# A change to a kernel

A Trainium2 kernel in raw Bass. Each change is traced through the code before it is run; then its result is given, and at the end why.

## The inputs

From the reference program:

~~~python
D_MODEL = 1024
BATCH = 1
SEQ = 512
DEPTH = 2
N_MEM = 256
BLOCK_Q = 128
MIX_WIDTH = D_MODEL
MEM_WIDTH = D_MODEL // 4
MAIN_WIDTH = MIX_WIDTH - MEM_WIDTH
MEM_HEADS = 4
MEM_DIM = MEM_WIDTH // MEM_HEADS
MLA_V = 64
MLA_HEADS = MAIN_WIDTH // MLA_V
MLA_NOPE = 64
MLA_ROPE = 32
MLA_QK = MLA_NOPE + MLA_ROPE
Q_LORA = 384
KV_LORA = 256
ROPE_THETA = 10000.0
MAX_POS_OFFSET = 4096
FOX_DIM = 64
FOX_HEADS = MAIN_WIDTH // FOX_DIM
EPS = 1e-6
N_A = (DEPTH + 1) // 2
N_B = DEPTH // 2
A_IN = Q_LORA + KV_LORA + MLA_ROPE + MEM_WIDTH + MIX_WIDTH
B_IN = 3 * MAIN_WIDTH + FOX_HEADS + MEM_WIDTH + MIX_WIDTH
CHUNK = 64
HGRN_BLOCK = 16
SB_BLOCK = 128
N_EVEN = (DEPTH + 1) // 2
N_ODD = DEPTH // 2
A_HEADS = 4
A_DK = 128
A_DV = 128
A_QK = A_HEADS * A_DK
A_V = A_HEADS * A_DV
B_HEADS = 4
B_HD = 128
B_WIDTH = B_HEADS * B_HD
P_EVEN = 2 * A_QK + 2 * A_V + 3 * B_WIDTH
MIX_EVEN = A_V + B_WIDTH
C_HEADS = 8
C_DQK = 64
C_DV = 128
C_QK = C_HEADS * C_DQK
C_V = C_HEADS * C_DV
def setup_inputs(seed=0):
    out = dict(first_inputs(seed))
    for name, value in second_inputs(seed + 1).items():
        if name != "x":
            out[name + "_2"] = value
    return out
def setup_inputs(seed=0):
    import zlib
    import numpy as np
    out = dict(_drawn_inputs(seed))
    spreads = {}
    factors = {'norm_pre': 2.839,
     'norm_post': 4.898,
     'mem_norm': 8.0,
     'q_norm_a': 6.825,
     'kv_norm_a': 4.431,
     'ada_b_2': 2.892,
     'norm_mix_g_2': 8.0,
     'norm_ffn_g_2': 8.0,
     'hgrn_norm_g_2': 8.0,
     'odd_conv_b_2': 64.0,
     'odd_norm_g_2': 64.0,
     'ffn_conv_b_2': 21.402,
     'final_g_2': 8.195,
     'odd_conv_w_2': 5.505}
    for name, (base, spread) in spreads.items():
        noise = np.random.default_rng([zlib.crc32(name.encode()), seed]).standard_normal(out[name].shape)
        drawn = base * np.exp(spread * noise) if base else spread * noise
        out[name] = jnp.asarray(drawn.astype(out[name].dtype))
    for name, factor in factors.items():
        out[name] = (out[name] * factor).astype(out[name].dtype)
    return out
~~~

## The kernel

This version passes the check below. Parts that the changes do not touch are left out, as marked.

~~~python
from contextlib import ExitStack
import numpy as np
import concourse.bass as bass
from concourse import mybir
P = 128
S = 512
NB = S // P
D = 1024
KT = D // P
M = 256
DEPTH = 2
EPS = 1e-6
# ... lines 13 to 22 left out
HG_HEADS = 4
ML_HEADS = 8
GROUP = 32
RING = 3
SPLIT = 2
# ... lines 28 to 33 stand in the diff
ADA_UNTIL = (18, 24, 36, 48)
ACC = 3
SUMS = 2 * 32
ALU = mybir.AluOpType
ACT = mybir.ActivationFunctionType
# ... lines 39 to 44 left out
WIDE = [S - P * j for j in range(NB)]
OFF = [0, 512, 896, 1152]
# ... lines 47 to 63 left out
for _n, _k in [("mem", 8), ("x_a", 8), ("cq", 3), ("ckv", 2), ("y_a", 8), ("x_b", 8), ("y_b", 8), ("x_even", 8),
               ("y_even", 8), ("u_ffn0", 8), ("x_ffn0", 8), ("ffn0/0", 12), ("ffn0/1", 10), ("u_odd", 8), ("x_odd", 8), ("y_odd", 8),
# ... lines 66 to 91 left out
    before = np.where(t <= s, -1e30, 0.0).astype(np.float32)
    return np.concatenate([c, m.reshape(P, -1), before], axis=1)
def weight_plan(a):
    def k8(name, w, lo, hi):
        v = w.rearrange("(t p) n -> p t n", p=P)
        return [(name, v[:, :, c:min(c + CHUNK, hi)], KT, min(CHUNK, hi - c)) for c in range(lo, hi, CHUNK)]
    def halves(name, w, lo, cols):
        v = w.rearrange("(t p) n -> p t n", p=P)
        return [(name, v[:, t:t + KT // 2, lo:lo + cols], KT // 2, cols) for t in (0, KT // 2)]
    plan = []
    ada = [("ada", c[1], KT, CHUNK) for l in range(DEPTH) for c in k8("ada", a["ada_w_2"][l], 0, 6 * D)]
    def add(chunks, behind=()):
        for n, c in enumerate(chunks):
            plan.append(c)
            for _ in range(behind[n] if n < len(behind) else 0):
                plan.append(ada.pop(0))
# ... lines 108 to 123 left out
    add(k8("in_b.gate", w, gates, gates + CHUNK) + k8("in_b.gate", w, gates + CHUNK, gates + 3 * P))
# ... lines 125 to 129 left out
    for name, lo, behind in (("qa", 0, (0, 1)), ("fa", 512, (1, 1)), ("ia", 1024, (1, 1)), ("qb", 2048, ()), ("kb", 2560, ()),
                          ("vb", 3072, ()), ("ga", 1536, (1, 1))):
        add(halves("even." + name, w, lo, 512) if name == "ia" else k8("even." + name, w, lo, lo + 512), behind)
    add(k8("even_out", a["even_w_out_2"][0], 0, D), (0, 1))
    def ffn(l):
        w = a["ffn_w_in_2"][l]
        v = a["ffn_w_out_2"][l].rearrange("(t p) n -> p t n", p=P)
# ... lines 137 to 143 stand in the diff
                    (0, int(l == 0 and (lo == 0 or c < 3 * CHUNK))))
    ffn(0)
    w = a["odd_w_in_2"][0]
    add(k8("odd.qk", w, 0, 512) + k8("odd.gates", w, 3008, 3088) + k8("odd.qk", w, 512, 1024)
# ... lines 148 to 150 left out
    add(k8("odd_out", a["odd_w_out_2"][0], 0, D))
    ffn(1)
# ... lines 153 to 169 left out
class Engine:
    def __init__(self, eng):
        self.eng, self.seen = eng, {}
    def wait_ge(self, sem, value):
        if self.seen.get(sem.name, 0) < value:
            self.eng.wait_ge(sem, value)
            self.seen[sem.name] = value
class Chain:
    def __init__(self, eng, sem):
        self.eng, self.sem, self.n = eng, sem, 0
    def step(self, ins):
        ins.then_inc(self.sem, 1)
# ... lines 182 to 184 left out
    def link(self, ins):
        self.step(ins)
        self.settle()
def two_block_kernel(nc, a, out):
# ... lines 189 to 192 left out
    with ExitStack() as ctx:
# ... lines 194 to 197 left out
        banks = [ctx.enter_context(nc.psum_tensor(f"bank{n}", [P, S], F32)) for n in range(8)]
        ssq_bank, mod_bank = banks[ROT], banks[ROT + 1]
        x = sb("x", [P, KT, S])
        ring = sb("ring", [P, RING, KT * CHUNK])
# ... lines 202 to 208 left out
        acc = sb("acc", [P, ACC, CHUNK])
        mod = sb("mod", [P, 6 * KT * DEPTH])
# ... lines 211 to 277 left out
        ye = pair("ye", 0, 16, KT, S)
        xf = pair("xf", 0, 16, KT, S)
        shift_acc, shift_cols = at("shift_acc", 114, CHUNK)[:, :], at("shift_cols", 115, 4)[:, :]
        hsp = pair("hsp", 36, 60, 12, S)
# ... lines 282 to 289 left out
        yo = pair("yo", 0, 16, KT, S)
# ... lines 291 to 294 left out
        grow = [at(f"grow{n}", 112 + 2 * n if n < 4 else 101 + 2 * (n - 4), S) for n in range(8)]
# ... lines 296 to 298 left out
        den_sq, head_rs, floors = grow[4][:, 0:P], grow[6][:, 0:P], grow[7][:, 0:P]
# ... lines 300 to 326 left out
        dve_step, act_step = sem("dve_step"), sem("act_step")
# ... lines 328 to 333 left out
        gates_moved, g_log = sem("gates_moved"), sem("gate_log")
        grows_ready, m_ready = sem("gate_rows_ready"), sem("gate_maxima_ready")
# ... lines 336 to 342 left out
        shift_summed, first_scaled, first_biased = sem("shift_product_summed"), sem("first_tiles_scaled"), sem("first_tiles_biased")
        qk_conv, qk_silu, qk_pads, pads = sem("qk_conv"), sem("qk_ready"), sem("qk_pads"), sem("conv_pads")
# ... lines 345 to 352 left out
        tiles, index, chunks, rotation = [], {}, [], []
        released, tile_chunk, mark, shift_at = [], [], {}, {}
# ... lines 355 to 374 left out
        def _(eng):
# ... lines 376 to 419 left out
            def done(ins):
                ins.then_inc(filled, 1)
# ... lines 422 to 454 left out
            def features(key, owner, ws, cols, xs, kts, ready, n=S):
                b = bank(key, owner)
                for k in range(kts):
                    pe.wait_ge(xl_ready, SPLIT_AT[ready] + k + 1)
                    mm = three(b[0:cols.stop - cols.start, 0:n], ws, cols, xs, k, slice(0, n), k == 0, k == kts - 1)
                done(mm)
            def tokens(key, owner, ws, cols, xs, kts, blk, ready):
                b = bank(key, owner)
                pe.wait_ge(xl_ready, SPLIT_AT[ready] + kts)
# ... lines 464 to 508 left out
            def wide(keys, owner, ws, xs, kts, ready, n=S, behind=None):
                bs = [bank(key, owner) for key in keys]
                for k in range(kts):
                    pe.wait_ge(xl_ready, SPLIT_AT[ready] + k + 1)
# ... lines 513 to 535 left out
            def token_group(stage, g, owner, ready, xs, lag, between=None):
                bs = []
                for half in range(2):
                    m, ws = chunk(stage)
                    kts, cols = ws[0].shape[1], ws[0].shape[2]
                    for blk in range(NB):
                        if half == 0:
                            bs.append(bank((stage, g, blk), owner))
                            pe.wait_ge(xl_ready, SPLIT_AT[ready] + kts)
                        else:
                            pe.wait_ge(xl_ready, SPLIT_AT[ready] + 2 * kts)
# ... lines 547 to 690 left out
            def attention(l, projected_last):
# ... lines 692 to 753 left out
                stage, ready = ("out_a", "out_b")[l], ("y_a", "y_b")[l]
                places = {}
                def outputs(c, m, ws, ts, ks):
                    for k in ks:
                        pe.wait_ge(xl_ready, SPLIT_AT[ready] + k + 1)
# ... lines 759 to 797 left out
            def out_first(l):
                stage, ready = ("out_a", "out_b")[l], ("y_a", "y_b")[l]
# ... lines 800 to 867 left out
            def diagonal():
                pe.wait_ge(hg_ready, HG_HEADS)
# ... lines 870 to 873 left out
            def outer(n):
                pe.wait_ge(hx_ready, n + 1)
                for h in range(HG_HEADS):
                    b = bank(("lv", n, h), "dve")
                    X = hx[n % 2]
                    if n == len(HG_LEVELS):
                        pairs = [(slice(0, P), 0, slice(P, 2 * P)), (slice(2 * P, 3 * P), P, slice(3 * P, S))]
                    else:
                        pairs = [(slice(0, P), 0, slice(M, S)), (slice(P, 2 * P), M, slice(M, S))]
# ... lines 883 to 941 left out
            def stick_later_keys(h):
                pe.wait_ge(soft_masked, h + 1)
                for j in range(NB):
# ... lines 945 to 950 left out
                    for i in range(j):
                        nb, c0 = TRI_BANK[i]
                        lo = c0 + (j - i) * P
                        mm = eng.matmul(zs[nb][:, lo:lo + WIDE[j]], nones, src, start=False,
                                        stop=(j == NB - 1), skip_group_check=True)
                mm.then_inc(stick_sums, 1)
            def stick_apply(h):
                b = side(("so", h), "act", ("so", h - 1) if h else ("hs",))
                wait_emptied(pe, ("z", h, 2))
                for j in range(NB):
                    mm = eng.matmul(b[:, j * P:S], vb[:, j, h * P:(h + 1) * P],
                                    stick[:, OFF[j]:OFF[j] + WIDE[j]], start=(j == 0), stop=(j == NB - 1))
                done(mm)
            def head_squares():
                b = side(("hs",), "dve", None)
                pe.wait_ge(hot_set, 2)
                for h in range(HG_HEADS):
                    pe.wait_ge(sq_heads, h + 1)
                    for g in range(NB):
                        mm = eng.matmul(group(b, g), hot(h), hq[:, h, g * P:(g + 1) * P], start=(h == 0),
                                        stop=(h == HG_HEADS - 1), skip_group_check=True)
# ... lines 972 to 986 left out
            for h in range(HG_HEADS - 1):
                recurrent_output(h)
            stick_scores(0)
            recurrent_output(HG_HEADS - 1)
            wait_emptied(pe, ("even.vb", 1, NB - 1))
            for h in range(HG_HEADS):
                if h == HG_HEADS - 1:
                    for g in range(HG_HEADS):
# ... lines 995 to 1000 left out
                if h >= 1:
                    stick_apply(h - 1)
                stick_later_keys(h)
                ada_sums(1)
            def shift_columns(j):
                b = bank(("shift", j), "dve")
                pe.wait_ge(shift_summed, j)
                for t in range(2):
                    mm = eng.matmul(b[:, 2 * t:2 * t + 2], shift_acc[:, t * P:(t + 1) * P], ones[:, 0:2],
                                    start=True, stop=True, skip_group_check=True)
                done(mm)
            def first_chunk(j, stage, ready, last, tmp_last):
# ... lines 1013 to 1016 left out
                for k in range(KT):
                    pe.wait_ge(xl_ready, SPLIT_AT[ready] + k + 1)
                    for t, place in enumerate(places):
                        for i, (a_, b_) in enumerate(((0, 0), (0, 1), (1, 0))):
                            mm = eng.matmul(place[1][:, :], ws[a_][:, k, t * P:(t + 1) * P], us[b_][k],
                                            start=(k == 0 and i == 0), stop=(k == KT - 1 and i == 2))
                        if k == KT - 1:
                            opened_at(place, first_tiles[j][t], "act")
                            done(mm)
                    if k == 1:
                        ssq_summed()
                    if k == 3:
# ... lines 1029 to 1039 stand in the diff
                        bs = [b for _, b in places]
                    else:
                        bs = [bank(stage + (2 * c + t,), "dve") for t in range(2)]
                    k0 = 0
                    for i in range(parts):
                        m, ws = chunk(stage[0])
                        if not places:
                            tile_chunk[-1] = tile_chunk[-2] = m
                        kt = ws[0].shape[1]
                        order = [(k, t) for k in range(kt) for t in range(2)]
                        if c == 3 and i == parts - 1:
                            order.sort(key=lambda kt_: (kt_[1], kt_[0]))
                        for k, t in order:
                            if places and (k, t) == (2, 0):
                                between()
                            pe.wait_ge(xl_ready, SPLIT_AT[ready] + k0 + k + 1)
                            for b in bs[t:t + 1]:
                                first, end = k0 + k == 0, (i == parts - 1 and k == kt - 1)
                                for j, (a_, b_) in enumerate(((0, 0), (0, 1), (1, 0))):
                                    mm = eng.matmul(b[:, :], ws[a_][:, k, t * P:(t + 1) * P], xs[b_][:, k0 + k, :],
                                                    start=(first and j == 0), stop=(end and j == 2))
                                if end and places:
                                    opened_at(places[t], stage + (t,), "dve")
                                if end:
                                    done(mm)
                        k0 += kt
                        if i < parts - 1:
                            mm.then_inc(w_part, 1)
                            counts["part"] += 1
                            chunk_done(m, counts["part"])
                        else:
                            chunk_done(m)
                    if counts["sum"] < 48:
# ... lines 1073 to 1079 stand in the diff
                        for g, owner in (("a", "act"), ("g", "dve")):
                            if (part, t, g) == (0, 0, "a"):
                                first_chunk(2 * l + 1, f"ffn{l}.a", f"u_ffn{l}", *used_up(f"x_ffn{l}", 3 + 2 * l))
                            else:
                                m, ws = chunk(f"ffn{l}.{g}")
                                wide([("f" + g, l, t + i) for i in range(2)], owner, ws, xf, KT, f"x_ffn{l}")
# ... lines 1086 to 1093 stand in the diff
                first_sq = counts["sq"] + KT - 2
                def products(ws, k0, k, t, half, end):
                    pe.wait_ge(xl_ready, SPLIT_AT[ready] + k0 + k + 1)
                    toks = slice(half * M, (half + 1) * M)
                    for j, (a_, b_) in enumerate(((0, 0), (0, 1), (1, 0))):
                        mm = eng.matmul(places[2 * half + t][1][:, 0:M], ws[a_][:, k, t * P:(t + 1) * P],
                                        hsp[b_][:, k0 + k, toks], start=(k0 + k == 0 and j == 0), stop=(end and j == 2))
# ... lines 1101 to 1135 left out
                for half in range(2):
                    for t in range(2):
# ... lines 1138 to 1144 left out
                        tile_chunk[-1] = m
# ... lines 1146 to 1157 left out
            ffn(0)
# ... lines 1159 to 1161 left out
            features(("og_rows",), "act", ws, slice(0, 80), xo, KT, "x_odd")
# ... lines 1163 to 1165 left out
            pe.wait_ge(grows_ready, 1)
# ... lines 1167 to 1187 left out
            def ml_apply(h):
# ... lines 1189 to 1200 left out
                for j in range(NB):
                    for g in range(j, NB):
                        c = OFF[j] + (g - j) * P
                        mm = eng.matmul(group(ssq_bank, g), hot(h), W[:, c:c + P], start=(h == 0 and j == 0),
                                        stop=(h == ML_HEADS - 1 and j == g), skip_group_check=True)
                mm.then_inc(den_summed, 1)
            def ml_squares(h):
                if h == 0:
                    pe.wait_ge(mod_ready, 4)
                pe.wait_ge(sq_heads, HG_HEADS + h + 1)
# ... lines 1211 to 1214 left out
            def ml_scale(h):
                free_at = (odd_y, h + 1) if h < 2 else (xl_ready, SPLIT_AT["y_odd"] + h + 1)
                if h < ROT:
                    b = bank(("yb", h), free_at)
                else:
                    b = opened(("yb", h), free_at, (ssq_bank, mod_bank)[h - ROT])
# ... lines 1221 to 1240 left out
                    ml_squares(h)
                if heads[1] < ML_HEADS - 1:
                    ml_weights(pair + 1)
            og_tile(KT - 1)
# ... lines 1245 to 1251 stand in the diff
        def odd_y_of(h):
            return og[:, h, :] if h < 2 else tiles[index[("yb", h)]][3][:, :]
        def heads_of(columns, heads):
            return columns.rearrange("p (j r) -> p j r", r=GROUP)[:, :, 0:heads]
# ... lines 1256 to 1264 left out
        def transposed(eng, who, l, h, owner):
            for g in (0, 1) if owner == "act" else (2,):
# ... lines 1267 to 1269 left out
                for i in BLOCKS[g]:
# ... lines 1271 to 1275 left out
                    ins = eng.activation(dst, src, ACT.Copy) if owner == "act" else eng.tensor_copy(dst, src)
                ins.then_inc(emptied[owner], 1)
        @block.sync
        def _(eng):
# ... lines 1280 to 1283 left out
            for n, (name, src, kt, cols) in enumerate(plan):
                if n == DEPTH:
                    eng.dma_start(x_tok[:], a["x"][0].rearrange("(b p) d -> p b d", p=P)).then_inc(loaded_x, 16)
                if n >= RING:
                    user = chunks[n - RING]
                    sp.wait_ge({"pe": wl_ready, "ada": ada_done, "mem": mem_low}[user], chunks[:n - RING + 1].count(user))
                    for j, first in shift_at.items():
                        if first == n - RING:
                            sp.wait_ge(shift_summed, j)
# ... lines 1293 to 1305 left out
        def _(eng):
# ... lines 1307 to 1315 left out
            def split_weights(upto):
                while used["w"] < min(upto, len(released)):
                    m = used["w"]
                    n = pe_at[m]
                    act.wait_ge(*(released[m - SPLIT] if m >= SPLIT else (filled, mark["mem.v"])))
                    act.wait_ge(landed[n % RING], landing[n])
                    w = plan[n][2] * plan[n][3]
                    h = w // 2 if m in halved else 0
                    eng.activation(wh[:, m % SPLIT, h:w], ring[:, n % RING, h:w], ACT.Copy).then_inc(wh_ready, 1)
                    used["w"] += 1
            def split_half(m):
                n = pe_at[m]
                act.wait_ge(*released[m - SPLIT])
                act.wait_ge(landed[n % RING], landing[n])
                h = plan[n][2] * plan[n][3] // 2
                eng.activation(wh[:, m % SPLIT, 0:h], ring[:, n % RING, 0:h], ACT.Copy).then_inc(wh_half, 1)
                halved.append(m)
            def empty(key, out, func=ACT.Copy, part=None, owner="act", **kw):
                split_weights(tile_chunk[index[key]] + 2)
                b = take(act, key, owner)
                eng.activation(out, b[:, :] if part is None else b[part], func, **kw).then_inc(emptied[owner], 1)
            def high(src, dst, sem_in=None, value=0):
                if sem_in is not None:
# ... lines 1339 to 1449 left out
            def attention(l, values_last=None):
# ... lines 1451 to 1453 left out
                for h in range(16 + 1):
                    if h < 16:
                        par = h % 2
                        scale = -1.0 if h < HEADS else HD ** -0.5
                        for g, blocks in enumerate(BLOCKS):
# ... lines 1459 to 1462 left out
                            for i in blocks:
                                n, c, po = keys(h, i), column(h, i), packed(h, i)
                                ins = eng.activation(probs[:, par, po:po + n], b[:, c:c + n], ACT.Exp,
                                                     bias=nmx[:, par, i:i + 1], scale=scale,
                                                     accum_out=rsum[:, par, i:i + 1])
                            ins.then_inc(emptied["act"], 1)
# ... lines 1469 to 1551 left out
            def shift(l, part, tmp, dst):
# ... lines 1553 to 1605 left out
            for h in range(HG_HEADS):
# ... lines 1607 to 1613 left out
                if h == HG_HEADS - 1:
                    wait_emptied(act, ("even.ga", HG_HEADS - 1))
                    eng.activation(y2[:, 0:HG_HEADS, :], y2[:, 0:HG_HEADS, :], ACT.Silu).then_inc(ga_silu, 1)
# ... lines 1617 to 1666 left out
            def out_second(*stage, j):
                load_roots()
                act.wait_ge(mod_ready, j + 1)
                for t in range(KT):
                    split_weights(tile_chunk[index[stage + (t,)]] + (2 if t < KT - 1 else 3))
                    wait_emptied(act, stage + (t,))
                    square(x[:, t, :], t)
                    eng.activation(unscaled[j][0][t], x[:, t, :], ACT.Copy, scale=gmod[:, j, t:t + 1]).then_inc(xh_ready, 1)
                root()
            def shift_first(j, l, part, dst):
                tmps = (ssq_bank, peek(act, ("tmp", j)))
                if j == 3:
                    act.wait_ge(conv_ready, FT)
                for t in range(KT):
                    if t == 4:
                        split_weights(tile_chunk[index[first_tiles[j][1]]] + 3)
# ... lines 1683 to 1685 left out
                    eng.activation(dst[0][:, t, :], tmps[t % 2][:, :], ACT.Identity, bias=mod[:, col:col + 1]
                                   ).then_inc(xh_ready, 1)
                    if t == 5:
                        for n in range(2):
                            empty(first_tiles[j][n], first_dst[j][n])
            def bias_first(j):
                wait_emptied(act, ("shift", j))
                for t in range(2):
                    act.wait_ge(first_scaled, 2 * j - 1 + t)
                    eng.activation(first_dst[j][t], first_dst[j][t], ACT.Identity, bias=shift_cols[:, 2 * t:2 * t + 1]
                                   ).then_inc(first_biased, 1)
            for t in range(2, KT):
                if t < 4:
                    act.wait_ge(y_heads, t + 1)
                else:
                    if t == 4:
                        stick_out(HG_HEADS - 1)
                    wait_emptied(act, ("so", t - 4))
                high(y2[:, t, :], ye[0][:, t, :])
            split_weights(mark["stick"] + 4)
            out_second("even_out", j=1)
            shift_first(1, 0, 3, xf)
            def ffn(l):
                for part, (lo, hi) in enumerate(FFN_PARTS):
                    for t0 in range(lo, hi + 1, 2):
                        if t0 == 0:
                            bias_first(2 * l + 1)
                        elif t0 < hi:
                            for t in (t0, t0 + 1):
# ... lines 1715 to 1717 left out
                                empty(("fa", l, t), a_raw[t % 2][:, 2:2 + S])
                        if t0 > lo:
                            for t in (t0 - 2, t0 - 1):
                                split_weights(tile_chunk[index[("fg", l, t)]] + (2 if t0 < hi else 3))
                                wait_emptied(act, ("fg", l, t))
                                high(prod[:, t % 2, :], hsp[0][:, t - lo, :])
                        if t0 < hi:
                            split_weights(tile_chunk[index[("fa", l, t0)]] + 3)
                            for t in (t0, t0 + 1):
# ... lines 1727 to 1729 left out
                    if part == 0:
                        for t in range(KT):
                            split_weights(tile_chunk[index[(f"ffn{l}.out", part, t)]] + 2)
                if l == 0:
                    out_second(f"ffn{l}.out", 1, j=2)
# ... lines 1735 to 1740 stand in the diff
            split_weights(tile_chunk[index[("og_rows",)]] + 3)
            act.wait_ge(gates_moved, 16)
            log_of(grow[1][0:8, :], grow[2][0:8, :], g_log)
            for t in range(4, KT):
                empty(("odd.qk", t), qk_raw[:, t, 3:3 + S])
            act.wait_ge(m_ready, 1)
            for g in range(NB):
                ins = eng.activation(floors[g * GROUP:g * GROUP + 8, :], grow[6][0:8, g * P:(g + 1) * P], ACT.Exp,
                                     scale=-2.0)
            ins.then_inc(floor_rows, 1)
# ... lines 1751 to 1754 left out
            def decay_arguments(h):
# ... lines 1756 to 1759 left out
                for j in range(NB):
                    ins = eng.activation(dec[h % 2][:, OFF[j]:OFF[j] + WIDE[j]], above[:, j * P:S], ACT.Relu,
                                         bias=ngcol[:, j, h:h + 1])
                ins.then_inc(dec_arg, 1)
# ... lines 1764 to 1767 left out
            for s in range(2):
                for b in range(NB):
# ... lines 1770 to 1774 left out
                    empty(("odd.v", s, b), vo[:, b, S * s:S * (s + 1)])
                    if (s, b) == (1, 0):
                        decays(0)
                if s == 0:
                    split_weights(tile_chunk[index[("odd.v", 0, NB - 1)]] + 2)
                    silu_qk(range(4))
                    split_weights(tile_chunk[index[("odd.v", 0, NB - 1)]] + 3)
                    silu_qk(range(4, KT))
            split_weights(mark["mlstm"] + 2)
            def og_gate(t):
                empty(("odd.og", t), og[:, t, :], ACT.Sigmoid)
# ... lines 1786 to 1801 left out
            eng.activation(den_sq, ssq_bank[:, 0:P], ACT.Square).then_inc(den_squared, 1)
# ... lines 1803 to 1806 left out
            for t in range(KT):
                act.wait_ge(odd_y, t + 1)
                high(odd_y_of(t), yo[0][:, t, :])
                if t == 1:
                    split_half(mark["mlstm"] + 5)
# ... lines 1812 to 1818 left out
        def _(eng):
# ... lines 1820 to 1831 left out
            def ada_steps(count):
                for _ in range(count):
                    j = used["ada"]
                    n = ada_at[j]
                    w = ring[:, n % RING, :].rearrange("p (t n) -> p t n", t=KT)
                    dve.wait_ge(cs_ready, 1)
                    dve.wait_ge(landed[n % RING], landing[n])
                    keep_sums(j - 1)
                    s = acc[:, j % ACC, :]
                    chain.link(eng.tensor_scalar(s, w[:, 0, :], cs[:, 0:1], None, ALU.mult))
                    for k in range(1, KT):
                        ins = eng.scalar_tensor_tensor(out=s, in0=w[:, k, :], scalar=cs[:, k:k + 1], in1=s,
                                                       op0=ALU.mult, op1=ALU.add)
                        if k < KT - 1:
                            chain.link(ins)
                        else:
                            ins.then_inc(ada_done, 1)
                    used["ada"] += 1
            def add_squares(pair):
                i = used["squares"]
                dve.wait_ge(sq_ready, i + 2)
                if pair == 0:
                    ins = eng.tensor_tensor(sq_sum[:, :], sq[:, i % 2, :], sq[:, (i + 1) % 2, :], ALU.add)
                else:
                    dve.wait_ge(sq_added, used["pairs"])
                    chain.link(eng.tensor_tensor(sq_sum[:, :], sq_sum[:, :], sq[:, i % 2, :], ALU.add))
                    ins = eng.tensor_tensor(sq_sum[:, :], sq_sum[:, :], sq[:, (i + 1) % 2, :], ALU.add)
                ins.then_inc(sq_added, 1)
                used["pairs"] += 1
                used["squares"] += 2
            def inverse(count, width, groups=NB, squares=None):
# ... lines 1863 to 1869 left out
                if k == BY_GROUP:
                    v = var[rows, k % 2, :]
                    eng.tensor_scalar(v, ssq_bank[rows, 0:P], 1.0 / width, EPS, ALU.mult, ALU.add).then_inc(ssq_taken, 1)
# ... lines 1873 to 1884 left out
            def scale_by(k, src, dst, gains, ready, n=S):
                rs = root_of(k)
                for t, g in enumerate(gains):
                    eng.scalar_tensor_tensor(out=dst[:, t, 0:n], in0=src[:, t, 0:n], scalar=g, in1=rs[:, 0:n],
                                             op0=ALU.mult, op1=ALU.mult).then_inc(ready, 1)
# ... lines 1890 to 1892 left out
            def low(src, dst, shift=None):
                used["x"] += 1
                dve.wait_ge(xh_ready, used["x"])
                hi, lo = dst
                hi = hi.bitcast(F32)
                if shift is None:
                    eng.tensor_tensor(lo, src, hi, ALU.subtract).then_inc(xl_ready, 1)
# ... lines 1900 to 1922 left out
            def empty(key, out, part=None):
                b = take(dve, key, "dve")
                eng.tensor_copy(out, b[:, :] if part is None else b[part]).then_inc(emptied["dve"], 1)
# ... lines 1926 to 1931 left out
            def low_memory(n, hi, lo):
                dve.wait_ge(mem_high, n + 1)
                eng.tensor_tensor(lo, ring[:, n % RING, :], hi.bitcast(F32), ALU.subtract).then_inc(mem_low, 1)
# ... lines 1935 to 2005 left out
            def attention(l, keys_last=None):
# ... lines 2007 to 2014 left out
                for h in range(16 + 1):
                    par = h % 2
                    if h < 16:
                        scale = (MLA_SCALE, 1.0)[l] if h < HEADS else HD ** -0.5
                        for g, blocks in enumerate(BLOCKS):
                            b = peek(dve, ("s", l, h, g))
                            if h < HEADS:
                                for i in blocks:
                                    c, n = column(h, i), keys(h, i)
                                    ins = eng.tensor_tensor_reduce(
                                        out=b[:, c:c + n], in0=b[:, c:c + n], in1=key_mask[:, S - n:S], scale=-scale,
                                        scalar=3e38, op0=ALU.add, op1=ALU.min, accum_out=nmx[:, par, i:i + 1])
                                ins.then_inc(nmx_ready, 1)
# ... lines 2028 to 2075 left out
            def scaled_rows(key, dst, part=slice(0, P), scale=None):
                b = tiles[index[key]][3][part, :]
                if scale is None:
# ... lines 2079 to 2086 left out
            ada_steps(5)
            def log_sigmoid(z, t, lf, s_log):
                dve.wait_ge(s_log, 1)
                chain.link(eng.scalar_tensor_tensor(out=lf, in0=z, scalar=0.0, in1=t, op0=ALU.min, op1=ALU.subtract))
# ... lines 2091 to 2093 left out
            empty(("f",), fr[0], (slice(0, HEADS), slice(0, S)))
            chain.link(eng.memset(fr[5], 1.0))
            for t in range(3, KT):
                if t % 2 == 0:
                    ada_steps(1)
                empty_scaled(("in_b.gate", t), gate[:, t, :])
                if t == 3:
                    log_sigmoid(fr[0], fr[1], fr[2], f_log)
# ... lines 2102 to 2108 left out
            for name, dst, scale in (("in_b.q", qf, HD ** -0.5), ("in_b.k", kf, 1.0)):
                if dst is kf:
                    dve.wait_ge(frows_moved, 16 * 2)
                for t in range(6):
                    if t % 2 == 0:
                        ada_steps(1)
# ... lines 2115 to 2118 left out
            def modulation(l, half):
# ... lines 2120 to 2123 left out
                chain.link(eng.tensor_tensor(mod[:, cols], mod[:, cols], vecs[:, P + 24 * n:P + 24 * n + 24], ALU.add))
                tile, row, _ = VEC_ROWS[("norm_mix_g_2", "norm_ffn_g_2")[half]]
                g = vecs[:, tile * P + row + 8 * l:tile * P + row + 8 * l + 8]
                eng.scalar_tensor_tensor(out=gmod[:, n, :], in0=mod[:, 24 * n + 8:24 * n + 16], scalar=1.0, in1=g,
# ... lines 2128 to 2130 left out
            def modulated(j, l, part, tmp, dst):
                c = 48 * l + 8 * part
                normed_split([gmod[:, j, t:t + 1] for t in range(KT)], tmp, dst,
                             [mod[:, c + t:c + t + 1] for t in range(KT)])
            def low_unscaled(j, t):
                used["x"] += 1
                dve.wait_ge(xh_ready, used["x"])
                hi, lo = unscaled[j][0][t], unscaled[j][1][t]
                eng.scalar_tensor_tensor(out=lo, in0=x[:, t, :], scalar=gmod[:, j, t:t + 1], in1=hi.bitcast(F32),
                                         op0=ALU.mult, op1=ALU.subtract).then_inc(xl_ready, 1)
            def shift_product(j, l, part):
# ... lines 2142 to 2152 stand in the diff
                        ins.then_inc(shift_summed, 1)
            def modulated_behind(j, l, part, dst):
                inverse(3, D, squares=2)
                low_unscaled(j, KT - 1)
# ... lines 2157 to 2162 stand in the diff
                split_normed(rs, [gmod[:, j, t:t + 1] for t in range(KT)], [ssq_bank[:, :], peek(dve, ("tmp", j))[:, :]], dst,
                             [mod[:, c + t:c + t + 1] for t in range(KT)], scale_first)
            modulated(0, 0, 0, tmp_e, xe)
            tile, row, _ = VEC_ROWS["hgrn_lb_2"]
            lb_in = vecs[:, tile * P + row:tile * P + row + 4]
            eng.tensor_tensor(lbt[:, 0, :], lb_in, lb_in, ALU.subtract).then_inc(lb_diff, 1)
# ... lines 2169 to 2171 left out
            chain.link(eng.tensor_tensor(lbt[:, 2, :], lbt[:, 2, :], lbt[:, 2, :], ALU.subtract))
            eng.tensor_scalar(lbt[:, 3, :], lbt[:, 2, :], -1.0, 1.0, ALU.mult, ALU.add).then_inc(lb_ready, 1)
            ada_steps(5)
            modulation(0, 1)
            def masked(key, n, last=None):
                for h in range(HG_HEADS):
                    if last is not None:
# ... lines 2179 to 2186 left out
            def level(n):
# ... lines 2188 to 2194 left out
                if n >= 2:
                    peek(dve, ("lv", n - 2, HG_HEADS - 1))
                chain.step(eng.tensor_tensor(xl, kl, pbl, ALU.mult))
                eng.tensor_tensor(xr, qr, pfr, ALU.mult).then_inc(hx_ready, 1)
            def double(n):
# ... lines 2200 to 2202 left out
                shape = [P, HG_HEADS * S // (2 * half), half]
# ... lines 2204 to 2209 left out
            dve.wait_ge(hg_ready, HG_HEADS)
# ... lines 2211 to 2222 left out
            for h in range(HG_HEADS):
                empty(("lv", n, h), at_1[:, h, :], (slice(0, P), slice(0, 256)))
            for h in range(HG_HEADS):
                empty(("lv", n + 1, h), at_2[:, h, :])
            def head_variances():
                b = take(dve, ("hs",), "dve")
                chain.link(eng.transpose(b[:, P:2 * P], b[:, 0:P]))
                u = heads_of(hrs, HG_HEADS)
                eng.tensor_scalar(u, heads_of(b[:, P:2 * P], HG_HEADS), 1.0 / P, EPS, ALU.mult, ALU.add
# ... lines 2232 to 2242 left out
            def softplus(h):
# ... lines 2244 to 2246 left out
                for j in range(3):
                    b = peek(dve, ("z", h, j))
                    peek(dve, ("ho", HG_HEADS - 1))
                    n = S if j == 0 else 384
                    c = slice(OFF[j], OFF[j] + n)
                    ins = eng.scalar_tensor_tensor(out=soft[:, c], in0=b[:, 0:n], scalar=0.0, in1=lnb[:, c],
                                                   op0=ALU.max, op1=ALU.add)
                ins.then_inc(soft_ready, 1)
            softplus(0)
            head_variances()
            ada_steps(1)
            softplus(1)
            ada_steps(1)
            softplus(2)
            for h in range(HG_HEADS):
                head_norm(h)
            softplus(3)
            for h in range(HG_HEADS):
                head_output(h)
# ... lines 2266 to 2275 stand in the diff
                                             in1=x[:, t, :], op0=ALU.mult, op1=ALU.add).then_inc(emptied["dve"], 1)
                    if summed and t % 2 and t < KT - 2:
                        add_squares(t // 2)
                    if behind is not None:
                        for u in (t - 1, t) if t % 2 and t < KT - 2 else (t,) if t == KT - 2 else ():
                            low_unscaled(behind[0], u)
            lows(y2, ye, KT)
            out_second(("even_out",), 0, 2, steps=(2,), behind=(1, 0, 3))
            modulated_behind(1, 0, 3, xf)
            def ffn(l):
# ... lines 2286 to 2302 left out
                for part, (lo, hi) in enumerate(FFN_PARTS):
                    for t0 in range(lo, hi + 1, 2):
                        if t0 < hi:
                            convolve(t0)
                            convolve(t0 + 1)
# ... lines 2308 to 2314 stand in the diff
                        if t0 < hi:
                            for t in (t0, t0 + 1):
                                b = take(dve, ("fg", l, t), "dve")
                                dve.wait_ge(gelu_ready, l * FT + t + 1)
# ... lines 2319 to 2324 stand in the diff
                stage = ("ffn1.out", 1)
                def residual(t, half):
                    b = take(dve, stage + (t, half), "dve")
                    toks = slice(half * M, (half + 1) * M)
                    col = 48 + 8 * 5 + t
                    eng.scalar_tensor_tensor(out=x[:, t, toks], in0=b[:, 0:M], scalar=mod[:, col:col + 1],
                                             in1=x[:, t, toks], op0=ALU.mult, op1=ALU.add).then_inc(emptied["dve"], 1)
                def variance(half):
                    rows = slice(half * 2 * GROUP, (half + 1) * 2 * GROUP)
                    dve.wait_ge(end_sums, half + 1)
                    eng.tensor_scalar(var[rows, 0, :], ssq_bank[rows, 0:P], 1.0 / D, EPS, ALU.mult, ALU.add
# ... lines 2336 to 2351 left out
                out_tile(0, 1)
                variance(1)
                inverse_columns(1)
                out_tile(3, 0)
# ... lines 2356 to 2376 stand in the diff
                    wait_emptied(dve, ("odd.qk", t))
                u = qkc[:, t, :]
                chain.link(eng.tensor_scalar(u, qk_raw[:, t, 0:S], wcol(0, t), vec("odd_conv_b_2", t),
                                             ALU.mult, ALU.add))
                for k in range(1, 4):
                    ins = eng.scalar_tensor_tensor(out=u, in0=qk_raw[:, t, k:k + S], scalar=wcol(k, t), in1=u,
                                                   op0=ALU.mult, op1=ALU.add)
                    if k < 3:
# ... lines 2385 to 2390 stand in the diff
            eng.tensor_scalar(ngcol.rearrange("p a b -> p (a b)"), b[:, 0:NB * ML_HEADS], -1.0, None, ALU.mult
                              ).then_inc(emptied["dve"], 1)
            ada_steps(1)
            modulation(1, 1)
            dve.wait_ge(floor_rows, 1)
            eng.tensor_scalar(floors, floors, EPS, None, ALU.mult).then_inc(floor_rows, 1)
# ... lines 2397 to 2409 left out
            chain.link(eng.scalar_tensor_tensor(out=ds, in0=ds, scalar=EPS, in1=floors, op0=ALU.mult, op1=ALU.max))
# ... lines 2411 to 2416 left out
            for h in range(ML_HEADS + 1):
# ... lines 2418 to 2422 left out
                if h >= 1:
                    low(odd_y_of(h - 1), (yo[0][:, h - 1, :], yo[1][:, h - 1, :]))
            out_second(("odd_out",), 1, 2, behind=(3, 1, 3))
            modulated_behind(3, 1, 3, xf)
            ffn(1)
            out_halves()
        @block.gpsimd
        def _(eng):
# ... lines 2431 to 2433 left out
            def low_weights(upto):
                while low_done[0] < min(upto, len(released)):
# ... lines 2436 to 2439 left out
                    if h:
                        pool.wait_ge(wh_half, halved.index(m) + 1)
                        eng.tensor_tensor(wl[:, m % SPLIT, 0:h], ring[:, n % RING, 0:h],
                                          wh[:, m % SPLIT, 0:h].bitcast(F32), ALU.subtract)
                    pool.wait_ge(wh_ready, m + 1)
                    eng.tensor_tensor(wl[:, m % SPLIT, h:w], ring[:, n % RING, h:w],
                                      wh[:, m % SPLIT, h:w].bitcast(F32), ALU.subtract).then_inc(wl_ready, 1)
# ... lines 2447 to 2451 left out
            low_weights(tile_chunk[index[("in_a.gate", KT - 1)]] + 2)
# ... lines 2453 to 2456 left out
            def low_piece(m, i):
# ... lines 2458 to 2461 left out
                ins = eng.tensor_tensor(wl[:, m % SPLIT, cols], ring[:, n % RING, cols],
                                        wh[:, m % SPLIT, cols].bitcast(F32), ALU.subtract)
                if i == PIECES - 1:
                    ins.then_inc(wl_ready, 1)
# ... lines 2466 to 2504 left out
            def triangle(v, op, last):
                for j in range(NB):
                    d = v[:, OFF[j]:OFF[j] + P]
                    ins = eng.affine_select(out=d, in_=d, compare_op=op, fill=0.0, base=0, pattern=[[1, P]],
                                            channel_multiplier=-1)
                ins.then_inc(last, 1)
# ... lines 2511 to 2516 left out
            def zero_pads(first):
                pool.wait_ge(scaled, first)
                for n in range(2):
                    ins = eng.memset(a_raw[n][:, 0:2], 0.0)
                ins.then_inc(pads, 1)
            low_weights(tile_chunk[index[("even_out", KT - 1)]] + 3)
# ... lines 2523 to 2525 left out
            eng.memset(qk_raw[:, :, 0:3], 0.0).then_inc(qk_pads, 1)
            low_weights(tile_chunk[index[("og_rows",)]] + 2)
            wait_emptied(pool, ("og_rows",))
            eng.dma_start(grow[1][0:8, :], grow[0][8:16, :]).then_inc(gates_moved, 16)
            low_weights(tile_chunk[index[("odd.qk", KT - 1)]] + 2)
            pool.wait_ge(m_ready, 1)
            eng.dma_start(maxima, grow[5][0:ML_HEADS, :]).then_inc(maxima_stored, 16)
# ... lines 2533 to 2555 left out
            low_weights(tile_chunk[index[("odd_out", KT - 1)]] + 3)
# ... lines 2557 to 2570 left out
~~~

## The check

Each version is built for the chip and then run in the instruction-level simulator with its race detector on. The run must end, and the outputs must be finite and agree with the reference within bounds. A version can fail by a data race, a semaphore race, a deadlock, NaN or inf, wrong values, a read of memory that it has not written, or a refusal by the build. The simulator fills memory that was never written with NaN and refuses most reads of bytes that still belong to an earlier tile.

## Change 1, to the kernel above

~~~diff
--- before.py
+++ after.py
@@ -28,6 +28,7 @@
 BY_GROUP = 5
 CHUNK = 256
 PIECES = 8
+FFN_ADA = {(0, 0): (0, 0), (0, 3): (1, 1)}
 OUT_BY_ACT = ((0, 0), (1, 0), (1, 1), (2, 0), (2, 1))
 OUT_ORDER = ((0, 0), (1, 0), (0, 1), (1, 1), (2, 0), (3, 0), (2, 1), (3, 1))
 ROT = 6
@@ -137,7 +138,7 @@
         for lo, hi in FFN_PARTS:
             pairs = zip(k8(f"ffn{l}.a", w, lo * P, hi * P), k8(f"ffn{l}.g", w, FFN + lo * P, FFN + hi * P))
             for n, (x, g) in enumerate(pairs):
-                add([x, g], (0, 1) if l == 0 else ())
+                add([x, g], FFN_ADA.get((lo, n), (0, 1)) if l == 0 else ())
             half = (hi - lo) // 2
             for c in range(0, D, CHUNK):
                 add([(f"ffn{l}.out", v[:, t:t + half, c:c + CHUNK], half, CHUNK) for t in (lo, lo + half)],
@@ -1029,11 +1030,11 @@
                         norm_spread(last)
                         b = bank(("tmp", j), tmp_last)
                         done(eng.matmul(b[:, 0:2], ident, ones[:, 0:2], start=True, stop=True))
+                    if k == 5:
+                        shift_columns(j)
                 chunk_done(m)
-            def out_second(stage, parts, xs, ready, between=None, pairs=4, ahead=None):
+            def out_second(stage, parts, xs, ready, between=None, pairs=4):
                 for c in range(pairs):
-                    if c == 3 and ahead is not None:
-                        shift_columns(ahead)
                     places = []
                     if between is not None and c == 0:
                         places = [reserve() for t in range(2)]
@@ -1073,7 +1074,7 @@
                         ada_sums(1)
             def used_up(name, n):
                 return (scaled, n * KT), (xl_ready, SPLIT_AT[name] + KT)
-            out_second(("even_out",), 1, ye, "y_even", lambda: stick_apply(HG_HEADS - 1), ahead=1)
+            out_second(("even_out",), 1, ye, "y_even", lambda: stick_apply(HG_HEADS - 1))
             def ffn(l):
                 for part, (lo, hi) in enumerate(FFN_PARTS):
                     for t in range(lo, hi, 2):
@@ -1086,8 +1087,7 @@
                                 chunk_done(m)
                             if l == 0:
                                 ada_sums(1)
-                    out_second((f"ffn{l}.out", part), 2, hsp, f"ffn{l}/{part}", pairs=3 if part and l else 4,
-                               ahead=2 if part and l == 0 else None)
+                    out_second((f"ffn{l}.out", part), 2, hsp, f"ffn{l}/{part}", pairs=3 if part and l else 4)
             def out_halves():
                 stage, ready = ("ffn1.out", 1), "ffn1/1"
                 places = [reserve() for _ in range(4)]
@@ -1245,7 +1245,7 @@
             warm(1)
             for h in range(ML_HEADS):
                 ml_scale(h)
-            out_second(("odd_out",), 1, yo, "y_odd", ahead=3)
+            out_second(("odd_out",), 1, yo, "y_odd")
             ffn(1)
             out_halves()
             assert len(chunks) == len(plan)
@@ -1735,6 +1735,8 @@
             ffn(0)
             shift_first(2, 1, 0, xo)
             bias_first(2)
+            split_half(tile_chunk[index[("og_rows",)]] + 1)
+            split_weights(tile_chunk[index[("og_rows",)]] + 2)
             for t in range(2, 4):
                 empty(("odd.qk", t), qk_raw[:, t, 3:3 + S])
             empty(("og_rows",), grow[0][0:16, :], ACT.Identity, part=(slice(64, 80), slice(0, S)), bias=bf[0:16, 1:2])
@@ -2142,11 +2144,12 @@
                 n = shift_at[j]
                 w = ring[:, n % RING, :].rearrange("p (t n) -> p t n", t=KT)
                 c = 48 * l + 8 * part
+                partial = ssq_bank[:, 0:CHUNK]
                 dve.wait_ge(landed[n % RING], landing[n])
-                chain.link(eng.tensor_scalar(shift_acc, w[:, 0, :], mod[:, c:c + 1], None, ALU.mult))
+                chain.link(eng.tensor_scalar(partial, w[:, 0, :], mod[:, c:c + 1], None, ALU.mult))
                 for k in range(1, KT):
-                    ins = eng.scalar_tensor_tensor(out=shift_acc, in0=w[:, k, :], scalar=mod[:, c + k:c + k + 1], in1=shift_acc,
-                                                   op0=ALU.mult, op1=ALU.add)
+                    ins = eng.scalar_tensor_tensor(out=partial if k < KT - 1 else shift_acc, in0=w[:, k, :],
+                                                   scalar=mod[:, c + k:c + k + 1], in1=partial, op0=ALU.mult, op1=ALU.add)
                     if k < KT - 1:
                         chain.link(ins)
                     else:
@@ -2157,6 +2160,7 @@
                 rs = root_of(used["norm"] - 1)
                 c = 48 * l + 8 * part
                 def scale_first():
+                    empty(("shift", j), shift_cols, (slice(0, P), slice(0, 4)))
                     for t in range(2):
                         wait_emptied(dve, first_tiles[j][t])
                         eng.tensor_tensor(first_dst[j][t], first_dst[j][t], rs[:, :], ALU.mult).then_inc(first_scaled, 1)
@@ -2266,10 +2270,8 @@
             def out_second(stage, l, part, summed=True, steps=(), count=KT, behind=None):
                 for t in range(count):
                     ada_steps(steps.count(t))
-                    if behind is not None and t == 4:
+                    if behind is not None and t == KT - 2:
                         shift_product(*behind)
-                    if behind is not None and t == KT - 2:
-                        empty(("shift", behind[0]), shift_cols, (slice(0, P), slice(0, 4)))
                     b = take(dve, stage + (t,), "dve")
                     col = 48 * l + 8 * part + t
                     eng.scalar_tensor_tensor(out=x[:, t, :], in0=b[:, :], scalar=mod[:, col:col + 1],
@@ -2308,7 +2310,8 @@
                             if l == 0:
                                 if t0 == lo and part == 1:
                                     modulation(1, 0)
-                                ada_steps(1)
+                                if t0:
+                                    ada_steps(1)
                         if t0 > lo:
                             for t in (t0 - 2, t0 - 1):
                                 low(prod[:, t % 2, :], (hsp[0][:, t - lo, :], hsp[1][:, t - lo, :]))
@@ -2319,6 +2322,8 @@
                                 dve.wait_ge(xl_ready, used["x"])
                                 eng.tensor_tensor(prod[:, t % 2, :], b[:, :], gel[t % 2][:], ALU.mult
                                                   ).then_inc(emptied["dve"], 1)
+                            if l == 0 and t0 == 6:
+                                ada_steps(1)
                     out_second((f"ffn{l}.out", part), l, 5, part == 1, () if l else ((0, 2, 4, 6), (0, 2, 4))[part],
                                KT - 2 if part and l else KT, (2, 1, 0) if part and l == 0 else None)
             def out_halves():
@@ -2356,21 +2361,9 @@
                 out_tile(3, 1)
             ffn(0)
             modulated_behind(2, 1, 0, xo)
-            gr = [g[0:8, :] for g in grow]
-            dve.wait_ge(gates_moved, 16)
-            log_sigmoid(gr[1], gr[2], gr[3], g_log)
-            chain.link(eng.memset(floors, 1.0))
-            chain.link(eng.memset(gr[2], 1.0))
-            chain.link(eng.tensor_tensor_scan(gr[6], gr[2], gr[3], 0.0, ALU.mult, ALU.add))
-            eng.tensor_tensor(gr[4], gr[0], gr[6], ALU.subtract).then_inc(grows_ready, 1)
-            dve.wait_ge(grows_ready, 1)
-            chain.link(eng.tensor_tensor_scan(gr[5], gr[2], gr[4], 0.0, ALU.mult, ALU.max))
-            eng.tensor_tensor(gr[6], gr[6], gr[5], ALU.add).then_inc(m_ready, 1)
             def wcol(k, t):
                 return vec("odd_conv_w_2", KT * k + t)
-            ada_steps(1)
-            dve.wait_ge(qk_pads, 1)
-            for t in range(KT):
+            def convolve_qk(t):
                 if t < 2:
                     dve.wait_ge(first_biased, 2 + t + 1)
                 else:
@@ -2385,6 +2378,22 @@
                         chain.link(ins)
                     else:
                         ins.then_inc(qk_conv, 1)
+            dve.wait_ge(qk_pads, 1)
+            for t in range(4):
+                convolve_qk(t)
+            gr = [g[0:8, :] for g in grow]
+            dve.wait_ge(gates_moved, 16)
+            log_sigmoid(gr[1], gr[2], gr[3], g_log)
+            chain.link(eng.memset(floors, 1.0))
+            chain.link(eng.memset(gr[2], 1.0))
+            chain.link(eng.tensor_tensor_scan(gr[6], gr[2], gr[3], 0.0, ALU.mult, ALU.add))
+            eng.tensor_tensor(gr[4], gr[0], gr[6], ALU.subtract).then_inc(grows_ready, 1)
+            dve.wait_ge(grows_ready, 1)
+            chain.link(eng.tensor_tensor_scan(gr[5], gr[2], gr[4], 0.0, ALU.mult, ALU.max))
+            eng.tensor_tensor(gr[6], gr[6], gr[5], ALU.add).then_inc(m_ready, 1)
+            ada_steps(1)
+            for t in range(4, KT):
+                convolve_qk(t)
                 if t == 4:
                     ada_steps(1)
             b = take(dve, ("gcol",), "dve")
~~~

### Trace

1. Hunks in order.
- `FFN_ADA` and `add(...)`: ada chunks behind ffn0 pairs 0 and 3 change.
- `shift_columns(j)` moves from before output pair 3 to `k == 5` of `first_chunk`, changing its rotation position. The three `ahead` arguments go.
- ScalarE: `split_half` and `split_weights` on the chunk after `og_rows` (`wh`, `wh_half`, `wh_ready`).
- `shift_product`: partial sums go to `ssq_bank[:, 0:CHUNK]`; only the last op writes `shift_acc`.
- `scale_first` now empties `("shift", j)`. VectorE `out_second` runs the product at t = 6 instead of 4.
- VectorE ffn0: no ada step at t0 = 0, one extra after the products at t0 = 6.
- VectorE odd part: convolutions 0..3 run before the gate scans, 4..7 after.

2. Ada totals. Part 0 has 12*128/256 = 6 pairs. Before: 6 chunks. After: 0+1+1+2+1+1 = 6. VectorE steps at t0 = 2, 4, 6, 6, 8, 10 also total 6. Part 1 starts at t0 = 12, so `if t0:` holds and t0 == 6 never occurs there. The totals match.

3. Can TensorE wait for an ada step that VectorE reaches too late? Counting back from 48: three steps after ffn0, 3+4 in its outputs, 5+6 in its parts, so 27 are done before ffn0. The `ada_sums` lines and their guard are partly omitted. ffn0 gives 6+4+4+4 = 18 sums, with 26 sums before ffn0 and 44 after it. At t = 0 and t = 2 nothing is summed. At t = 4 the 27th and 28th are, the 28th matched by t0 = 2, whose `fa` tiles precede the sum on TensorE. At t = 6 the 29th and 30th are summed, the 30th supplied by the first step of t0 = 6; at t = 10 the 31st and 32nd, the 32nd supplied by t0 = 8. `modulation(1, 0)` needs 36 = 26+6+4. This count shows no deadlock, subject to the omitted guard.

4. Ring around pair 3: a3(n), ada(n+1), g3(n+2), ada(n+3), a4(n+4), g4(n+5), ada(n+6). ScalarE's `+ 3` at t0 = 6 wants a4, whose slot held ada n+1. VectorE does that step after convolving 6 and 7, whose `a_raw` tiles ScalarE emptied earlier. Chunk n+6 needs the second step, after the products 6 and 7. Those need g3 and gelu, not g4. No cycle appears.

5. Shift weights lifetime. The load of chunk n+3 waits `sp.wait_ge(shift_summed, j)`. At t = 6 VectorE still reads slot n%3 before that increment. In even_out, loading n itself needs chunk n-3, an ada chunk that VectorE steps at t = 2, before the product. ScalarE's tile 7 request for `+ 3` reaches at most n+1 and follows tile 6. The slot stays protected.

6. Operands. `scalar_tensor_tensor` has in0 in SBUF and in1 in PSUM, with a fp32 PSUM output for k = 1..6 and SBUF for k = 7. The Trainium skill's PSUM page allows one tensor input from PSUM and 4-byte writes. The partial is 256*4 = 1024 bytes within one bank. Each partial write uses `chain.link` before the next read, so same-engine read-after-write has its wait.

7. Is `ssq_bank` idle before the product? Its j = 3 predecessor is `yb` head 6, read by ScalarE in `high` and VectorE in `low`, which waits `xh_ready`. TensorE's y_odd matmuls and output tiles follow. For j = 2, the earlier `shift_first` reads precede `xh_ready` values awaited by VectorE. Both readers close.

8. Can TensorE write `ssq_bank` during the product? TensorE reaches `ssq_summed()` after k = 1, whose printed wait is only for two split tiles. The former `shift_columns` wait preceded it; now that wait is at k == 5. VectorE has signalled `sq_added` for pairs 0..2 by the end of t = 5. If the first summing matmul waits on that alone, it meets the partials. If it awaits squares of tiles 6 or 7 first, it is ordered: those tiles are updated after `shift_product(*behind)`. The body of `ssq_summed` is omitted, so this stays open. The final squares, the variance read and `norm_spread` at k == 3 follow the product.

9. Rotation. Output tiles take positions 0..7, places 8 and 9, `rs` 10, tmp 11, shift 12. With six banks shift follows tile 6, emptied by VectorE without needing first_chunk. VectorE-owned order is tile 7, shift, then later tiles; `scale_first` empties shift before those. TensorE at k = 5 needs no first-tile empty, while `scale_first` waits for those afterwards. ScalarE empties them at t == 5 before `bias_first` waits for shift. That chain has an end.

10. `shift_cols` has a later writer but `bias_first` still has `wait_emptied(act, ("shift", j))`. `shift_acc` is read by TensorE after `shift_summed`. The next rewrite is a stage later, after VectorE took shift.

11. New splits. `shift_first(2)` has split qk0, qk1 and gates, so `og_rows + 1` is exactly next. `split_half` waits `released[m - SPLIT]`, qk1's completion, then writes the first half; `split_weights` writes the rest through `halved`. GpSimd waits `wh_half`, then `wh_ready`. qk1 can complete before ScalarE empties tiles 2 and 3, because it has its own banks. The old `empty(("og_rows",)...)` already demanded this chunk before the gate work, so its landing needs no later ada step.

12. Moved convolutions. Tiles 0 and 1 wait `first_biased` 3 and 4; tiles 2 and 3 wait ScalarE empties that precede `og_rows`. `qk_pads` still precedes all. `gates_moved` no longer precedes writes of `qkc` 0..3, whose address is omitted; no printed line shows an overlap. Scans keep all waits. Tiles 4..7 are emptied by ScalarE before its `m_ready` wait, so neither side circles.

13. Weighing. Printed counts, slots and waits agree. The riskiest new access is the VectorE partial in `ssq_bank` against `ssq_summed`; the t = 6 placement orders it only against sums needing tile 6 or later. The likely fault, if any, is a race there. No printed line proves it, so the forecast leans to a pass with real doubt.

Verdict before the run: it passes the check (chance of passing: 62 in 100).

### Result

The version failed with a data race.

~~~text
PsumBankConflict: PSUM bank conflict (core 0): PE WRITE(bank6) and the earlier DVE READ(bank6) both use PSUM bank 6, partitions 0-31, and nothing orders them: the earlier instruction is DVE instruction #983 and engine PE is only synchronized with DVE instructions through #973.
Prior Instruction I-14038 : DVE TensorScalarPtr wait:S[dve_step]>=305 out=[dt.float32@shift_acc_116_set:[[256, 128], [1, 256]]] in=[dt.float32@ring_set+5888:[[6144, 128], [1, 256]], dt.float32@mod_set+31:[[96, 128], [1, 1]], dt.float32@bank6_set:[[512, 128], [1, 256]]] op0=AluOpType.mult reverse0=False op1=AluOpType.add reverse1=False apply_transpose=False is_tensor_scalar_addr=False is_scalar_tensor_tensor=True is_tensor_tensor_scan=False negate_second_output=False  update:S[shift_product_summed]++1
Current Instruction I-4849 :  PE Matmult wait:S[square_pair_added]>=9 out=[dt.float32@bank6_set:[[512, 32], [1, 128]]] in=[dt.float32@sq_sum_49_set:[[512, 128], [1, 128]], dt.float32@consts_set+128:[[769, 128], [1, 32]]] start_tensor_calc=True stop_tensor_calc=False tile_size=(128, 32) tile_position=(0, 0) 
~~~

## Trying a fix

Step 8 names this fault and leaves it open. DVE #983, reading `mod` column 31, is the j = 1 product's last op; PE's first `sq_sum` matmul waits only for `square_pair_added>=9`, covering DVE through #973. The sums must wait for `shift_summed`, for every j.

~~~diff
--- before.py
+++ after.py
@@ -1026,4 +1026,5 @@
                             done(mm)
                     if k == 1:
+                        pe.wait_ge(shift_summed, j)
                         ssq_summed()
                     if k == 3:
~~~

The last product op increments `shift_summed` after all partial reads, and the wait stands before the summing matmuls for j = 1, 2 and 3. The product needs its landed chunk and output tiles through 5, all issued before `first_chunk`, so no cycle appears. No count or space total changes. What remains is a second fault hidden behind this one, in the `qkc` address or the split of the chunk after `og_rows`; a pass is likely. Chance of passing: 83 in 100.

The patched version passed the check.

The pass confirms that the wait on `shift_summed` orders the last partial read before the summing matmuls, and that no second fault showed in the check; the patched version was not run on a chip. It cures the fault and keeps every line of the change. It holds the sums and the matmuls from k = 2 on until the product has ended, where the change waited at k == 5; what overlap this gives up turns on the left-out bodies of `ssq_summed` and `norm_spread`. The other hunks were not tested alone.

## Why change 1 failed

The rule comes from the message and the Trainium skill's PSUM page: two engines on one bank and quadrant must be ordered. Before the change the partials lay in SBUF, in `shift_acc`, and the wait in `shift_columns` came before output pair 3. A chip could be harmed too: accesses that overlap in time raise `PSUM_COLLISION` and can give bad data, and even without a collision the matmul can replace partials. The chip case is not run.

The trace in hindsight. Step 8 found the pair of accesses and left it "open"; step 13 turned that into a pass because "No printed line proves it". Step 8 allowed that `ssq_summed` might await the squares of tiles 6 or 7.

The printed code pointed the other way. `add_squares` runs only for t = 1, 3, 5, so `sq_sum` is complete before the product, and `inverse(3, D, squares=2)` suggests that the last two squares are handled apart. The body of `ssq_summed` is left out; that its first matmul waits only for the pair sums is known from the message. Step 8 itself noted that the `shift_summed` wait had moved to k == 5. No printed edge ran from the last partial read to the matmul, so the race should have carried the forecast.

Step 13's "Printed counts, slots and waits agree" is therefore false for `ssq_bank`. The ada totals of step 2 and the one-PSUM-input check of step 6 hold on recount.

To carry over. When a change puts scratch values into a PSUM bank of which another engine accesses the same quadrants, find the wait that orders the last scratch access before that engine's next access. One raised earlier on the same queue, here `sq_added` at t = 5, does not cover a product at t = 6.
